# A change to a kernel

A Trainium2 kernel in raw Bass. Each change is traced through the code before it is run; then its result is given, and at the end why.

## The inputs

From the reference program:

~~~python
D_MODEL = 2048
BATCH = 1
SEQ = 512
DEPTH = 2
ROPE_THETA = 10000.0
ROPE_DIM = 64
Q_BLOCK = 128
NORM_EPS = 1e-6
NEG_INF = -1e30
DA_HEADS = 4
DA_QK_DIM = 64
DA_V_DIM = 128
DA_WIDTH = DA_HEADS * DA_V_DIM
DA_SUBLN_EPS = 1e-5
SW_HEADS = 16
SW_KV_HEADS = 2
SW_HEAD_DIM = 64
SW_WINDOW = 128
SW_WIDTH = SW_HEADS * SW_HEAD_DIM
SW_KV_WIDTH = SW_KV_HEADS * SW_HEAD_DIM
MLA_HEADS = 4
MLA_NOPE_DIM = 128
MLA_ROPE_DIM = 64
MLA_V_DIM = 128
MLA_Q_RANK = 512
MLA_KV_RANK = 512
MLA_WIDTH = MLA_HEADS * MLA_V_DIM
D_MIX = DA_WIDTH + SW_WIDTH + MLA_WIDTH
IN_SPLITS = (
    2 * DA_HEADS * DA_QK_DIM, 2 * DA_HEADS * DA_QK_DIM, DA_WIDTH, DA_WIDTH,
    SW_WIDTH, SW_KV_WIDTH, SW_KV_WIDTH, SW_WIDTH,
    MLA_Q_RANK, MLA_KV_RANK, MLA_ROPE_DIM, MLA_WIDTH,
)
D_IN = 5952
DEPTH_2 = 1
D_MIX_2 = D_MODEL
POOL_WIDTH = D_MIX_2 // 2
SSM_WIDTH = D_MIX_2 - POOL_WIDTH
POOL_WINDOWS = (2, 4, 8, 16)
N_POOL_GROUPS = len(POOL_WINDOWS)
POOL_GROUP = POOL_WIDTH // N_POOL_GROUPS
def setup_inputs(seed=0):
    out = dict(first_inputs(seed))
    for name, value in second_inputs(seed + 1).items():
        if name != "x":
            out[name + "_2"] = value
    return out
def setup_inputs(seed=0):
    import zlib
    import numpy as np
    out = dict(_drawn_inputs(seed))
    spreads = {}
    factors = {'diff_subln_w': 2.817,
     'sink_logits': 4.522,
     'mla_q_norm_w': 8.0,
     'mla_kv_norm_w': 8.0,
     'norm_gain_2': 8.0,
     'pool_scale_2': 23.295,
     'a_re_2': 64.0,
     'a_im_2': 62.968,
     'log_dt_2': 64.0,
     'b_re_2': 64.0,
     'b_im_2': 64.0,
     'c_re_2': 64.0,
     'c_im_2': 64.0,
     'final_gain_2': 7.711,
     'p_2': 8.0,
     'w_ple_2': 8.0,
     'w_ple_gate_2': 8.0}
    for name, (base, spread) in spreads.items():
        noise = np.random.default_rng([zlib.crc32(name.encode()), seed]).standard_normal(out[name].shape)
        drawn = base * np.exp(spread * noise) if base else spread * noise
        out[name] = __import__('jax').numpy.asarray(drawn.astype(out[name].dtype))
    for name, factor in factors.items():
        out[name] = (out[name] * factor).astype(out[name].dtype)
    return out
~~~

## The kernel

This version passes the check below. Parts that the changes do not touch are left out, as marked.

~~~python
from contextlib import ExitStack
import numpy as np
import concourse.bass as bass
from concourse import mybir
F32 = mybir.dt.float32
F32R = mybir.dt.float32r
BF16 = mybir.dt.bfloat16
I32 = mybir.dt.int32
ALU = mybir.AluOpType
ACT = mybir.ActivationFunctionType
AX = mybir.AxisListType.X
P = 128
T = 512
TT = T // P
D = 2048
KT = D // P
LAYERS = 2
RING = 4
# ... lines 19 to 28 left out
CHUNKS = T // 2
# ... lines 30 to 32 left out
CONST = {"ident": 0, "perm": 128, "mask": 256, "block": 512, "invf": 514, "icnt": 515, "end": 515 + 64}
# ... lines 34 to 36 left out
SSM_COLS = 3330
# ... lines 38 to 103 left out
class Chain:
    def __init__(self, eng, sem):
        self.eng, self.sem, self.n, self.i, self.per = eng, sem, 0, None, 0
    def link(self, ins):
        ins.then_inc(self.sem, 1)
        self.n += 1
        self.eng.wait_ge(self.sem, self.n if self.i is None else self.i * self.per + self.n)
    def mark(self, ins):
        ins.then_inc(self.sem, 1)
# ... lines 113 to 121 left out
def build_program(nc, x, positions, w_in, w_uq, w_ukv, w_out, p_2, w_in_2, w_pool_2, w_glu_2, w_out_2, w_ple_2,
                  w_ple_gate_2, params, ssm_params, consts, out):
    at, UNITS, ROUNDS = plan_units()
    with ExitStack() as ctx:
# ... lines 126 to 131 left out
        tiles = sb("tiles", [P, KT, T])
# ... lines 133 to 137 left out
        att = sb("att", [P, 9216])
# ... lines 139 to 141 left out
        cst = sb("cst", [P, CONST["end"]])
# ... lines 143 to 147 left out
        tiles_flat = tiles[:, :, :].rearrange("p k n -> p (k n)")
# ... lines 149 to 159 left out
        wide = att[:, 0:8192].rearrange("p (k n) -> p k n", k=KT)
# ... lines 161 to 176 left out
        ab_st = tiles_flat[:, 0:2048].rearrange("p (k r n) -> p k r n", k=8, r=2)
        ca_st = tiles_flat[:, 2048:4096].rearrange("p (k r n) -> p k r n", k=8, r=2)
        cb_st = cst[:, 256:512].rearrange("p (k n) -> p k n", k=8)
        gates_p = att[:, 4096:8192].rearrange("p (k n) -> p k n", k=8)
        tanh_s = [cos_t, sin_t]
# ... lines 182 to 191 stand in the diff
            return 2 + min(30, 30 * (m + 1) // STEPS)
        gemm_ps = ctx.enter_context(nc.psum_tensor("gemm_ps", [P, 2, T], F32))
# ... lines 194 to 196 left out
        x_dram = nc.dram_tensor("x_scratch", [P, KT, T], F32).ap()
        gate_dram = nc.dram_tensor("gate_scratch", [P, KT, T], F32).ap()
        raw_in = [sem(f"raw_in{i}") for i in range(RING)]
        whi_done = sem("whi_done")
        wlo_done = sem("wlo_done")
        mm_done = sem("mm_done")
        bank_taken = [sem("bank0_taken"), sem("bank1_taken")]
# ... lines 204 to 217 left out
        gates_in, x_back, x_out = sem("gates_in"), sem("x_back"), sem("x_out")
        xnew = sem("xnew")
# ... lines 220 to 226 left out
        ssm_in, ssm_tp, ssm_tpc = sem("ssm_in"), sem("ssm_tp"), sem("ssm_tpc")
# ... lines 228 to 237 left out
        for l in range(LAYERS):
            order += [f"cq{l}", f"ckv{l}", f"post{l}", f"x{l + 1}"]
        order += ["fin"]
        NORMS = {k: i for i, k in enumerate(order)}
# ... lines 242 to 246 left out
        def unit_end(key, units):
            return 2 * RING + 2 * (at[key][0] + units)
        ATT_ITEMS = 48
        FIRST = {"C": 0, "A": 16, "B": 32}
        SCALE = {"A": 64 ** -0.5, "B": 64 ** -0.5, "C": 192 ** -0.5}
# ... lines 252 to 259 stand in the diff
        for l in range(LAYERS):
            for key, t0 in (("cg", 12), ("ag", 0), ("bg0", 4), ("bg1", 8)):
                for r in range(2):
                    gate_rounds.append(at[(key, l)][1] + r)
# ... lines 264 to 267 left out
        def _(sp):
            def slot_free(u):
                sp.wait_ge(wlo_done, u + 1)
            def load(u, slot, dst, src, inc=32):
                sp.dma_start(dst, src).then_inc(raw_in[slot], inc)
            def wide_cols(key, w, col0, pairs):
                u0 = at[key][0]
                with sp.Fori(0, pairs) as i:
                    for j in range(4):
                        slot_free(u0 + i * 4 + j)
                        load(None, j, w_raw[:, j], w[:, j * UK:(j + 1) * UK, bass.ds(i * UC + col0, UC)])
            for l in range(LAYERS):
# ... lines 280 to 283 left out
                u0 = at[("ckr", l)][0]
                for j in range(4):
                    slot_free(u0 + j)
                    for half in range(2):
                        load(None, j, w_raw[:, j, :, half * 64:half * 64 + 64],
                             w[:, j * UK:(j + 1) * UK, C_KR:C_KR + 64], 16)
                u0 = at[("uq", l)][0]
# ... lines 291 to 302 left out
                u0 = at[("ukv", l)][0]
# ... lines 304 to 319 left out
            u0 = at[("wp", 0)][0]
            for g in range(4):
                slot_free(u0 + g)
                load(None, g, w_raw[:, g, 0:2], w_pool_2[0, g].rearrange("(k p) f -> p k f", p=P))
            wg = w_glu_2[0].rearrange("(k p) f -> p k f", p=P)
            u0 = at[("glu", 0)][0]
            with sp.Fori(0, 4) as i:
                for h in range(2):
                    for j in range(2):
                        slot_free(u0 + i * 4 + 2 * h + j)
                        for half in range(2):
                            load(None, 2 * h + j, w_raw[:, 2 * h + j, :, half * 128:half * 128 + 128],
                                 wg[:, j * UK:(j + 1) * UK, bass.ds(i * 256 + (h * 128 + 1024 - half * 1024), 128)], 16)
            wide_cols(("wo2", 0), w_out_2[0].rearrange("(k p) f -> p k f", p=P), 0, 8)
            wp = w_ple_2[0].rearrange("(k p) f -> p k f", p=P)
            u0 = at[("ple", 0)][0]
            with sp.Fori(0, 2) as i:
                for j in range(4):
                    slot_free(u0 + i * 4 + j)
                    load(None, j, w_raw[:, j, 0:2], wp[:, :, bass.ds(i * 1024 + j * 256, 256)])
            wide_cols(("pleg", 0), w_ple_gate_2[0].rearrange("(k p) f -> p k f", p=P), 0, 8)
            out_t = out[0].rearrange("(t p) d -> p t d", p=P)
            for c in range(4):
# ... lines 343 to 349 stand in the diff
            pool.nop().then_inc(wlo_done, RING)
            with pool.Fori(0, UNITS // RING) as i:
                for s in range(RING):
                    pool.wait_ge(whi_done, i * RING + (s + 1))
# ... lines 354 to 356 left out
        def _(act):
            own = Chain(act, act_own)
            split_to = [0]
            def split_one(u, slot, turn):
                act.wait_ge(raw_in[slot], turn * 32 + 32)
                act.wait_ge(mm_done, u * 2 + 2)
                act.copy(w_hi[:, slot], w_raw[:, slot]).then_inc(whi_done, 1)
            def split_until(u):
                a, b = split_to[0], min(u, UNITS)
                while a < b and (a % RING or b - a < 2 * RING):
                    split_one(a, a % RING, a // RING)
                    a += 1
                if b > a:
                    n = (b - a) // RING
                    with act.Fori(0, n) as i:
                        for s in range(RING):
                            split_one(i * RING + (a + s), s, i + a // RING)
                    a += n * RING
                    while a < b:
                        split_one(a, a % RING, a // RING)
                        a += 1
                split_to[0] = max(split_to[0], b)
            def through(key, units):
                split_until(at[key][0] + units + RING)
# ... lines 381 to 432 left out
            def attention(l, br, key, g0):
                u0 = at[key][0]
                for m in range(LAST):
                    if m in GATES_AT:
                        for f in range(2):
                            gate_step(g0 + GATES_AT[m], f)
# ... lines 439 to 441 left out
                        pt_step(l, br, m - 2)
                    if m < 16 and br == "B":
# ... lines 444 to 451 stand in the diff
            def param(dst, src):
                nonlocal n_par
# ... lines 454 to 461 left out
            for i, t in enumerate((sin_t, cos_t)):
# ... lines 463 to 465 left out
            split_until(RING)
            for kt in range(KT):
# ... lines 468 to 472 left out
                act.activation(act_hi[:, kt], tiles[:, kt], ACT.Copy, scale=C("pre", kt)).then_inc(hi_done, 1)
                if kt == 1:
# ... lines 475 to 481 stand in the diff
                root(f"cq{l}")
                for kt in range(4):
# ... lines 484 to 487 left out
                through(("ckv", l), 8)
# ... lines 489 to 494 left out
                for r in range(2):
                    through(("cg", l), 4 * r + 4)
# ... lines 497 to 499 left out
                through(("ukv", l), 4)
                attention(l, "C", ("ag", l), g + 2)
                through(("av", l), 8)
                attention(l, "A", ("bg0", l), g + 4)
                through(("bq", l), 4)
                act.wait_ge(sub_var, l + 1)
                act.activation(att[:, 2048:4096], att[:, 2048:4096], ACT.Sqrt).then_inc(sub_sqrt, 1)
                through(("bkv", l), 4)
                attention(l, "B", ("bg1", l), g + 6)
                split_until(at[("wo", l)][0] + RING)
# ... lines 510 to 514 left out
                act.dma_start(wide, gate_dram[:, :, :]).then_inc(gates_in, 16)
                for kt in range(KT):
                    act.wait_ge(y_ready, KT * l + kt + 1)
# ... lines 518 to 524 stand in the diff
                for kt in range(KT):
                    act.wait_ge(xnew, KT * l + kt + 1)
                    act.wait_ge(mm_done, unit_end(("wo", l), 32))
                    act.activation(act_hi[:, kt], tiles[:, kt], ACT.Copy,
# ... lines 529 to 540 stand in the diff
            through(("si", 0), 5)
            act.wait_ge(ssm_e0, 1)
            act.activation(rows[:, 0], rows[:, 0], ACT.Exp).then_inc(ssm_exp, 1)
            act.activation(rows[:, 2], rows[:, 1], ACT.Sin, scale=0.5)
            act.activation(rows[:, 3], rows[:, 3], ACT.Sin).then_inc(ssm_exp, 1)
            through(("si", 0), 16)
# ... lines 547 to 554 left out
            def gates_out(r):
                act.wait_ge(ssm_tp, 5)
                if r:
                    act.wait_ge(gate_out, 16 * (8 * LAYERS + r))
# ... lines 559 to 563 left out
                act.wait_ge(gates_in, 16 * LAYERS)
                act.dma_start(gate_dram[:, 2 * r:2 * r + 2, :], gate_raw[:, :, :]).then_inc(gate_out, 16)
            u0 = at[("sg", 0)][0]
            rounds_out = 0
            trig(0)
            for m in range(STEPS):
                while 4 * rounds_out + 4 <= units_by(m):
                    split_until(u0 + 4 * rounds_out + 4 + RING)
# ... lines 572 to 581 left out
            act.wait_ge(gate_out, 16 * 8 * (LAYERS + 1))
            act.wait_ge(gelu_in, 9)
            act.wait_ge(ssm_y, STEPS)
            act.dma_start(att[:, 0:8192].rearrange("p (k n) -> p k n", k=KT), gate_dram[:, :, :]).then_inc(gates_back, 16)
# ... lines 586 to 597 left out
            for r in range(4):
                through(("pi", 0), 4 * r + 4)
                for h in range(2):
                    for n in (4 * r + 2 * h, 4 * r + 2 * h + 1):
                        gate_tanh_step(n)
                    through(("pi", 0), min(16, 4 * r + 5 + h))
                if r < 2:
                    pool_split_hi(r)
            for h in range(2):
                through(("wp", 0), h + 1)
# ... lines 608 to 611 left out
            through(("wp", 0), 4)
            def split_y2(kt):
                if kt == 0:
                    act.wait_ge(y_ready, 2 * KT + 1)
                if kt == 8:
                    act.wait_ge(y_ready, 2 * KT + 2)
                    act.wait_ge(mm_done, unit_end(("glu", 0), 16))
# ... lines 619 to 629 stand in the diff
            act.dma_start(wide, x_dram[:, :, :]).then_inc(x_back, 16)
            act.dma_start(att[:, 8192:9216].rearrange("p (t d) -> p t d", t=4),
                          p_2[0, 0].rearrange("(t p) d -> p t d", p=P)).then_inc(p_in, 16)
            through(("wo2", 0), 4)
# ... lines 634 to 636 left out
            through(("wo2", 0), 32)
            act.wait_ge(mm_done, unit_end(("wo2", 0), 32))
            for kt in range(KT):
                act.wait_ge(bank_taken[kt % 2], at[("wo2", 0)][1] + kt // 2 + 2)
                act.copy(act_hi[:, kt], tiles[:, kt]).then_inc(hi_done, 1)
                if kt % 2:
                    through(("ple", 0), kt // 2 + 1)
            act.wait_ge(p_in, 16)
            act.wait_ge(pt_tp, 1)
# ... lines 646 to 654 stand in the diff
            for f in range(2):
                act.wait_ge(mm_done, unit_end(("pleg", 0), 31) + f + 1)
# ... lines 657 to 659 left out
            for kt in range(KT):
# ... lines 661 to 664 left out
        def _(dve):
            own = Chain(dve, dve_own)
            tt, ts, stt = dve.tensor_tensor, dve.tensor_scalar, dve.scalar_tensor_tensor
            def round_done(key, last_unit, f):
                dve.wait_ge(mm_done, last_unit * 2 + (2 * RING + 2 * at[key][0] + f + 1))
            def take(f, dst, scale=rstd, ps=gemm_ps):
                if scale is None:
# ... lines 672 to 674 left out
            def lo_part(version, kt, scale):
                dve.wait_ge(hi_done, VERS[version] + kt + 1)
                if scale is None:
                    ins = tt(act_lo[:, kt], tiles[:, kt], act_hi[:, kt].bitcast(F32), ALU.subtract)
                else:
                    ins = stt(act_lo[:, kt], tiles[:, kt], scale, act_hi[:, kt].bitcast(F32), ALU.mult, ALU.subtract)
                ins.then_inc(act_ready, 1)
            def square_sum(first):
                for kt in range(4):
# ... lines 684 to 686 left out
                    else:
                        own.link(tt(sq[:, 1], t, t, ALU.mult))
                        ins = tt(sq[:, 0], sq[:, 0], sq[:, 1], ALU.add)
                        if kt < 3:
                            own.link(ins)
                        else:
                            ins.then_inc(ssq_in, 1)
            def rms(norm, n_feat):
                to = rstd_lat if norm[0] == "c" else rstd[:]
                if norm[0] == "x":
                    dve.wait_ge(sq_used, KT * (int(norm[1:]) + 1))
                else:
                    dve.wait_ge(ssq_out, SSQ[norm])
                ts(to, o_ps[:, 0, :], 1.0 / n_feat, EPS, ALU.mult, ALU.add).then_inc(var_done, 1)
# ... lines 701 to 731 left out
            def max_step(l, br, m):
# ... lines 733 to 751 left out
                else:
# ... lines 753 to 755 left out
                    ts(sm[:, 4:4 + nc_], sm[:, 0:nc_], -SCALE[br], None, ALU.mult).then_inc(maxed, 1)
            def norm_step(l, br, m):
# ... lines 758 to 773 left out
                else:
                    own.link(dve.reciprocal(sm[:, 20:21], sm[:, 8:9]))
                    ts(p0, p0, sm[:, 20:21], None, ALU.mult).then_inc(normed, 1)
# ... lines 777 to 803 left out
            dve.tensor_copy(mask_b[:], cst[:, 384:512]).then_inc(ready, 1)
            dve.wait_ge(par_in, 16 * N_PAR)
            ang, turns = tiles[:, 14], tiles[:, 13]
            own.link(dve.tensor_copy(turns, tiles[:, 15].bitcast(I32)))
            own.link(ts(ang, turns, cst[:, 514:515], None, ALU.mult))
            for i, t in enumerate((sin_t, cos_t)):
                own.link(ts(turns, ang, 1 / TWO_PI, 0.25 * i, ALU.mult, ALU.add))
                own.link(ts(turns, turns, MAGIC, -MAGIC, ALU.add, ALU.add))
                own.link(stt(t[:], turns, -PI_1, ang, ALU.mult, ALU.add))
                own.link(stt(t[:], turns, -PI_2, t[:], ALU.mult, ALU.add))
                own.link(stt(t[:], turns, -PI_3, t[:], ALU.mult, ALU.add))
                own.link(ts(t[:], t[:], i * TWO_PI / 4, PI_SAFE, ALU.add, ALU.min))
                ts(t[:], t[:], -PI_SAFE, None, ALU.max).then_inc(trig_in, 1)
            tt(C("prod", 0, 2)[0:64], C("lam4", 0, 2)[0:64], C("lam4", 2, 2)[0:64], ALU.mult)
            tt(C("prod", 2, 2)[0:64], C("lam4", 4, 2)[0:64], C("lam4", 6, 2)[0:64], ALU.mult).then_inc(lam_sum, 1)
            for l in range(LAYERS):
                ts(C("sub", l), C("sub", l), 1.0 - LAM_INIT[l], None, ALU.mult)
            for kt in range(KT):
# ... lines 822 to 829 left out
            for l in range(LAYERS):
                own.link(ts(C("lam", l), C("lam", l), LAM_INIT[l], None, ALU.add))
# ... lines 832 to 838 stand in the diff
                        take(f, tiles[:, 12 + 2 * r + f], ps=s_ps if r else gemm_ps)
                dve.wait_ge(rcol_tp, l + 1)
# ... lines 841 to 851 left out
                for r, (u, dst) in enumerate(((0, 12), (1, 14), (None, 9))):
                    for f in range(2):
                        round_done(("uq", l), 2 + f if u is None else u, 1 if u is None else f)
# ... lines 855 to 882 left out
                for r in range(2):
                    for t in range(4):
                        round_done(("av", l), 4 * r + 3, t // 2)
                        ins = ts(tiles[:, 8 + t, r * 256:(r + 1) * 256],
                                 gemm_ps[:, t // 2, (t % 2) * 256:(t % 2) * 256 + 256], C("rcol", t), None, ALU.mult)
                        if t % 2:
                            ins.then_inc(bank_taken[t // 2], 1)
# ... lines 890 to 900 left out
                for i, ps in enumerate((s_ps, t_ps)):
                    ins = ts(att[:, 2048 + 1024 * i:3072 + 1024 * i], ps[:, :, :].rearrange("p a n -> p (a n)"),
                             1.0 / 128, SUB_EPS, ALU.mult, ALU.add)
                ins.then_inc(sub_var, 1)
# ... lines 905 to 915 left out
                for t in range(4):
                    ins = ts(v_b[:, t], gemm_ps[:, 1, t * 128:(t + 1) * 128], C("rcol", t), None, ALU.mult)
                ins.then_inc(bank_taken[1], 1)
                rope(l, "B", [tiles[:, 4 + k] for k in range(8)] + [k_b])
                dve.wait_ge(roped, l * ROPE_N + 20)
                for gg in range(2):
                    for half in range(2):
                        ins = dve.tensor_copy(k_dup[64 * half:64 * half + 64, gg], k_b[64 * gg:64 * gg + 64])
                ins.then_inc(kv_dup, 1)
# ... lines 925 to 927 left out
                for kt in range(KT + 1):
                    if kt < KT:
                        tt(tiles[:, kt], tiles[:, kt], wide[:, kt], ALU.mult).then_inc(y_ready, 1)
                    if kt:
                        dve.wait_ge(y_ready, KT * l + kt)
                        lo_part(f"y{l}", kt - 1, 0.5)
                own.link(dve.memset(sq[:, 0], 0.0))
                with dve.Fori(0, 8) as i:
                    own.enter(i, 4)
                    for f in range(2):
                        t = tiles_flat[:, bass.ds(i * 1024 + f * 512, T)]
# ... lines 939 to 947 left out
                pre = [C("pre", 16 + kt) if l == 0 else C("gain2", kt) for kt in range(KT)]
                for kt in range(KT + 1):
                    if kt < KT:
                        own.link(tt(tiles[:, kt], tiles[:, kt], rstd[:], ALU.mult))
                        stt(tiles[:, kt], tiles[:, kt], C("post", 16 * l + kt), wide[:, kt],
                            ALU.mult, ALU.add).then_inc(xnew, 1)
                    if kt:
# ... lines 955 to 977 stand in the diff
            own.link(stt(ang, tmp, -PI_2, ang, ALU.mult, ALU.add))
            own.link(stt(ang, tmp, -PI_3, ang, ALU.mult, ALU.add))
            own.link(ts(tmp, ang, 2 / TWO_PI, None, ALU.mult))
            own.link(ts(f_hi, tmp, 4096.0, MAGIC, ALU.mult, ALU.add))
            own.link(ts(f_hi, f_hi, -MAGIC, 1 / 4096, ALU.add, ALU.mult))
            own.link(tt(f_lo, tmp, f_hi, ALU.subtract))
            own.link(ts(sn, ang, PI_SAFE, -PI_SAFE, ALU.min, ALU.max))
            own.link(tt(den, are, are, ALU.mult))
            own.link(tt(tmp, aim, aim, ALU.mult))
            own.link(tt(den, den, tmp, ALU.add))
            dve.reciprocal(den, den).then_inc(ssm_e0, 1)
            dve.wait_ge(ssm_e0, 1)
            dve.wait_ge(ssm_exp, 3)
            mag = lre
            own.link(tt(tmp, half, half, ALU.mult))
# ... lines 993 to 1000 stand in the diff
            own.link(tt(q_re, q_re, den, ALU.mult))
# ... lines 1002 to 1014 stand in the diff
            own.link(tt(bb[:, 0], bb[:, 0], bt, ALU.subtract))
            own.link(tt(bb[:, 1], b_raw[:, 1], qc[0], ALU.mult))
            own.link(tt(bt, b_raw[:, 0], qc[1], ALU.mult))
# ... lines 1018 to 1024 stand in the diff
            own.link(tt(ab[:, 0], bb[:, 0], ac[0], ALU.mult))
            own.link(tt(bt, bb[:, 1], ac[1], ALU.mult))
            own.link(tt(ab[:, 0], ab[:, 0], bt, ALU.subtract))
            own.link(tt(ab[:, 1], bb[:, 1], ac[0], ALU.mult))
            own.link(tt(bt, bb[:, 0], ac[1], ALU.mult))
            own.link(tt(ab[:, 1], ab[:, 1], bt, ALU.add))
            dve.wait_ge(ssm_tpc, 2)
            for i, ps in enumerate((s_ps, t_ps)):
                ins = dve.tensor_copy(att[:, 1024 * i:1024 * i + 1024], ps[:, :, :].rearrange("p a n -> p (a n)"))
            ins.then_inc(ssm_tp, 1)
            take_inputs(2)
            dve.wait_ge(ssm_tpc, 3)
            for i, ps in enumerate((s_ps, t_ps)):
                for r in range(2):
                    for g in range(2):
                        src = ps[:, :, :].rearrange("p a (t r q g c) -> p (a t) r q g c", t=2, r=2, q=4, g=2)[:, :, r, :, g, :]
                        dst = c_st[:, 4 * i:4 * i + 4].rearrange("p t r (q g c) -> p t r q g c", q=4, g=2)[:, :, r, :, g, :]
# ... lines 1042 to 1048 stand in the diff
                  for r in range(2)]
            own.link(tt(ca4[0], c4[0], a4[0], ALU.mult))
            own.link(tt(ct, c4[1], a4[1], ALU.mult))
            own.link(tt(ca4[0], ca4[0], ct, ALU.add))
            take_inputs(3)
            own.link(tt(ca4[1], c4[1], a4[0], ALU.mult))
            own.link(tt(ct, c4[0], a4[1], ALU.mult))
            own.link(tt(ca4[1], ca4[1], ct, ALU.subtract))
            dve.wait_ge(ssm_tpc, 4)
# ... lines 1058 to 1064 stand in the diff
                ins = dve.tensor_copy(tiles_flat[:, 1024 * i:1024 * i + 1024], ps[:, :, :].rearrange("p a n -> p (a n)"))
            ins.then_inc(ssm_tp, 1)
            one = ones[:, 0:1].broadcast_to([P, CHUNKS])
            own.link(dve.tensor_tensor_scan(chunk_no, one, one, -1.0, ALU.mult, ALU.add))
            HALVES = [slice(h * CHUNKS, (h + 1) * CHUNKS) for h in range(2)]
            def angles(n):
                c, s = cs_sn[n % 2]
                last = [None, None]
                def op(h, ins):
                    last[h] = own.mark(ins)
                def after(h):
                    own.wait(last[h])
                for stage in range(7):
                    for h, v in enumerate(HALVES):
# ... lines 1079 to 1081 left out
                        if stage == 0:
                            op(h, ts(s[:, v], chunk_no, t_hi, MAGIC, ALU.mult, ALU.add))
                        elif stage == 1:
                            op(h, ts(s[:, v], s[:, v], -MAGIC, None, ALU.add))
# ... lines 1086 to 1089 left out
                        elif stage == 4:
                            op(h, ts(c[:, v], s[:, v], MAGIC, -MAGIC, ALU.add, ALU.add))
# ... lines 1092 to 1095 left out
            def state_step(n):
# ... lines 1097 to 1111 left out
                for z in (z_re, z_im):
                    if z is z_im:
                        dve.wait_ge(bu_read, n + 1)
                    for h, v in enumerate(HALVES):
                        mag = scol[:, 0, 2 * n + h:2 * n + h + 1].broadcast_to([P, CHUNKS])
# ... lines 1117 to 1175 left out
            for r in range(4):
# ... lines 1177 to 1183 left out
                for f in range(2):
                    dve.wait_ge(bank_taken[f], at[("pi", 0)][1] + r + 2)
                    pool_tile(r * 2 + f)
                    for n in (4 * r + 2 * f, 4 * r + 2 * f + 1):
                        dve.wait_ge(gate_tanh, 16 * LAYERS + n + 1)
# ... lines 1189 to 1211 left out
            for r in range(8):
# ... lines 1213 to 1217 left out
                ins = tt(tiles[:, 8 + r], tiles[:, 8 + r], gates_s[:, r], ALU.mult)
                if r == 7:
                    ins.then_inc(y_ready, 1)
# ... lines 1221 to 1223 left out
            dve.wait_ge(x_back, 16 * (LAYERS + 1))
            def add_residual(i):
                for f in range(2):
                    round_done(("wo2", 0), i * 4 + 3, f)
                    at_k = bass.ds(i * 1024 + f * 512, T)
                    tt(tiles_flat[:, at_k], gemm_ps[:, f, :], wide_flat[:, at_k], ALU.add).then_inc(bank_taken[f], 1)
# ... lines 1230 to 1246 left out
            with dve.Fori(0, 8) as i:
                own.enter(i, 6)
                for f in range(2):
                    at_k = bass.ds(i * 1024 + f * 512, T)
                    w, t = wide_flat[:, at_k], tiles_flat[:, at_k]
# ... lines 1252 to 1260 left out
            for kt in range(KT):
                stt(tiles[:, kt], tiles[:, kt], C("fgain", kt), rstd[:], ALU.mult, ALU.mult).then_inc(fin_scaled, 1)
        @block.tensor
        def _(pe):
# ... lines 1265 to 1268 left out
                pe.matmul(ps, left_hi, right_lo, start=False, stop=False, skip_group_check=True)
                return pe.matmul(ps, left_lo, right_hi, start=False, stop=last, skip_group_check=True)
# ... lines 1271 to 1276 stand in the diff
                        for k in range(nk):
                            st, en = first and k == 0, last and k == nk - 1
# ... lines 1279 to 1287 left out
                    if len(banks) == 1:
                        mm.then_inc(mm_done, 2)
                    elif jobs:
# ... lines 1291 to 1293 left out
            PAIR = [[cols(0)], [cols(128)]]
            V_PAIR = [[("t", 2 * b + t, 0, 256, 256 * t) for t in range(2)] for b in range(2)]
            def one_pair(key, p, j, op=wide_op, banks=PAIR, turn=0, ps=gemm_ps):
                u0, r0 = at[key]
                unit(p * 4 + (u0 + j), j, [p + r0, p + r0] if ps is gemm_ps else None, banks, op,
                     (j + turn) % 4 * UK, UK, j == 0, j == 3, ps)
            def ready_tiles(version, n):
                pe.wait_ge(act_ready, VERS[version] + n)
            def pairs(key, n, first=0, version=None, banks=PAIR, turn=0):
                with pe.Fori(first, n) as i:
                    for j in range(4):
                        if version:
                            ready_tiles(version, 4 * j + 4)
                        one_pair(key, i, j, banks=banks, turn=turn)
# ... lines 1308 to 1310 left out
            def x_square(v, kt):
                pe.wait_ge(sq_done, KT * v + kt + 1)
                pe.matmul(o_ps[:, 0, :], ones[:], sq[:, kt % 2], start=kt == 0, stop=kt == KT - 1).then_inc(sq_used, 1)
            def rope(l, br, views):
                for k, (t, sems) in enumerate(views):
# ... lines 1316 to 1390 left out
                mm.then_inc(pv_done, 1)
            def attention(l, br, key):
# ... lines 1393 to 1404 stand in the diff
            x_tok = att[:, 0:8192].rearrange("p (t d) -> p t d", t=TT)
            for kt in range(KT):
# ... lines 1407 to 1419 left out
                if kt % 4 == 1 and kt > 4:
                    ready_tiles("x0", kt - 1)
                    one_pair(("cq", 0), 0, kt // 4 - 1)
            x_square(0, KT - 1)
            ready_tiles("x0", KT)
            one_pair(("cq", 0), 0, 3)
            for l in range(LAYERS):
                if l == 0:
                    pe.wait_ge(lam_exp, 1)
                for j in range(4) if l else ():
# ... lines 1430 to 1432 left out
                    one_pair(("cq", l), 0, j)
# ... lines 1434 to 1440 left out
                u0, r0 = at[("ckr", l)]
# ... lines 1442 to 1445 left out
                u0, r0 = at[("uq", l)]
# ... lines 1447 to 1450 left out
                pe.wait_ge(wlo_done, u0 + 3 + RING + 1)
# ... lines 1452 to 1469 left out
                u0, r0 = at[("ukv", l)]
# ... lines 1471 to 1487 left out
                for j in range(4):
                    one_pair(("bq", l), 0, j)
# ... lines 1490 to 1496 left out
                for j in range(4):
                    one_pair(("bkv", l), 0, j, banks=[[cols(0)], [("t", t, 128, 128, 128 * t) for t in range(4)]])
# ... lines 1499 to 1508 left out
            for j in range(4):
                for kt in range(4 * j, 4 * j + 4):
                    x_square(LAYERS, kt)
                ready_tiles(f"x{LAYERS}", 4 * j + 4)
                one_pair(("si", 0), 0, j)
# ... lines 1514 to 1526 stand in the diff
                        ps = (s_ps if k < 4 else t_ps)[:, k % 4 // 2, (k % 2) * 256 + r * 128:(k % 2) * 256 + r * 128 + 128]
                        mm = pe.transpose(ps, c_raw[:, r, k].rearrange("p d n -> p (d n)") if v == 1 else bd[:, r, k], ident)
                mm.then_inc(ssm_tpc, 1)
            for v in range(2):
                pe.wait_ge(ssm_tp, 2 + v)
                state_rows(v)
                for j in range(4):
                    one_pair(("si", 0), 2 + v, j)
            pe.wait_ge(ssm_tp, 4)
            for n in range(32):
                k, q = n // 4, n % 4
                for r in range(2):
                    mm = pe.matmul(o_ps[32 * q:32 * q + 32, 0, 32 * k:32 * k + 32], bd[:, r, k, 32 * q:32 * q + 32],
                                   c_st[:, k, r, 32 * q:32 * q + 32], start=r == 0, stop=r == 1)
            mm.then_inc(ssm_tpc, 1)
            for j in range(2):
                one_pair(("sg", 0), 0, j)
# ... lines 1544 to 1595 left out
            u0, r0 = at[("wp", 0)]
# ... lines 1597 to 1599 left out
            u0, r0 = at[("glu", 0)]
# ... lines 1601 to 1617 left out
            u0, r0 = at[("ple", 0)]
# ... lines 1619 to 1651 left out
~~~

## The check

Each version is built for the chip and then run in the instruction-level simulator with its race detector on. The run must end, and the outputs must be finite and agree with the reference within bounds. A version can fail by a data race, a semaphore race, a deadlock, NaN or inf, wrong values, a read of memory that it has not written, or a refusal by the build. The simulator fills memory that was never written with NaN and refuses most reads of bytes that still belong to an earlier tile.

## Change 1, to the kernel above

~~~diff
--- before.py
+++ after.py
@@ -182,10 +182,13 @@
         gates_s = att[:, 0:4096].rearrange("p (k n) -> p k n", k=8)
         wide_flat = att[:, 0:8192]
         scol = sb("scol", [P, 7, 32])
-        b_raw = tiles_flat[:, 0:1024].rearrange("p (r k c) -> p r k c", r=2, k=32)
-        c_raw = tiles_flat[:, 1024:3072].rearrange("p (r k d n) -> p r k d n", r=2, k=8, d=2)
-        a_rows = tiles_flat[0:32, 3072:3328].rearrange("p (r n) -> p r n", r=2)
-        dt_rows = tiles_flat[0:32, 3328:3330]
+        SSM_AT = 4096
+        b_raw = att[:, SSM_AT:SSM_AT + 1024].rearrange("p (r k c) -> p r k c", r=2, k=32)
+        c_raw = att[:, SSM_AT + 1024:SSM_AT + 3072].rearrange("p (r k d n) -> p r k d n", r=2, k=8, d=2)
+        a_rows = att[0:32, SSM_AT + 3072:SSM_AT + 3328].rearrange("p (r n) -> p r n", r=2)
+        dt_rows = att[0:32, SSM_AT + 3328:SSM_AT + 3330]
+        rows = att[0:32, 7680:9216].rearrange("p (k n) -> p k n", k=12)
+        bd = tiles_flat[:, 0:2048].rearrange("p (r k n) -> p r k n", r=2, k=8)
         out_tok = wide_flat.rearrange("p (t d) -> p t d", t=TT)
         STEPS = 16
         def units_by(m):
@@ -252,8 +255,8 @@
         def item(l, br, m):
             return l * ATT_ITEMS + FIRST[br] + m, m // 4, m % 4
         LAST = 16 + 4
-        UNIT_AT = {0: 0, 2: 1, 5: 2, 7: 3, 10: 4, 12: 5, 15: 6, 17: 7}
-        GATES_AT = {8: 0, 18: 1}
+        HALF_AT = {h + h // 6: h for h in range(16)}
+        GATES_AT = {9: 0, 18: 1}
         ROPES = {"C": 0, "A": 3, "B": 11}
         ROPE_N = 20
         gate_rounds, gate_tile = [], []
@@ -343,7 +346,7 @@
                 sp.wait_ge(fin_ev, 4 * c + 4)
                 sp.dma_start(out_t[:, :, c * 512:(c + 1) * 512], out_tok[:, :, c * 512:(c + 1) * 512]).then_inc(fin_out, 16)
             sp.wait_ge(fin_out, 64)
-            sp.wait_ge(x_out, 16 * (LAYERS + 1))
+            sp.wait_ge(x_out, 32 * (LAYERS + 1))
             sp.wait_ge(gate_out, 16 * 8 * (LAYERS + 1))
         @block.gpsimd
         def _(pool):
@@ -444,8 +447,8 @@
                         exp_step(l, br, m)
                     if m - 1 in GATES_AT:
                         gate_store(g0 + GATES_AT[m - 1])
-                    if m in UNIT_AT:
-                        split_until(u0 + UNIT_AT[m] + 1 + RING)
+                    if m in HALF_AT and HALF_AT[m] % 2:
+                        split_until(u0 + HALF_AT[m] // 2 + 1 + RING)
             act.dma_start(cst[:, :], consts).then_inc(cst_in, 16)
             pos_i = tiles[:, 15, :].bitcast(I32)
             n_par = 0
@@ -475,7 +478,8 @@
                     act.wait_ge(lam_mm, 1)
                     act.activation(C("elam", 0, 4), s_ps[:, 0, 0:4], ACT.Exp).then_inc(lam_exp, 1)
             act.wait_ge(tok_ev, KT)
-            act.dma_start(x_dram[:, :, :], tiles[:, :, :]).then_inc(x_out, 16)
+            for half in range(2):
+                act.dma_start(x_dram[:, 8 * half:8 * half + 8, :], tiles[:, 8 * half:8 * half + 8, :]).then_inc(x_out, 16)
             root("x0")
             for l in range(LAYERS):
                 through(("cq", l), 8)
@@ -518,7 +522,7 @@
                     act.wait_ge(mm_done, unit_end(("bg1", l), 8))
                     act.activation(act_hi[:, kt], tiles[:, kt], ACT.Copy, scale=0.5).then_inc(hi_done, 1)
                 act.wait_ge(y_ready, KT * (l + 1))
-                act.wait_ge(x_out, 16 * (l + 1))
+                act.wait_ge(x_out, 32 * (l + 1))
                 act.dma_start(wide, x_dram[:, :, :]).then_inc(x_back, 16)
                 through(("wo", l), 32)
                 root(f"post{l}")
@@ -529,12 +533,10 @@
                                    scale=C("pre", 16 + kt) if l == 0 else C("gain2", kt)).then_inc(hi_done, 1)
                     act.wait_ge(sq_used, KT * (l + 1) + kt - 1)
                     act.activation(sq[:, kt % 2], tiles[:, kt], ACT.Square).then_inc(sq_done, 1)
-                act.wait_ge(xnew, KT * (l + 1))
-                act.dma_start(x_dram[:, :, :], tiles[:, :, :]).then_inc(x_out, 16)
+                    if kt % 8 == 7:
+                        act.dma_start(x_dram[:, kt - 7:kt + 1, :], tiles[:, kt - 7:kt + 1, :]).then_inc(x_out, 16)
                 root(f"x{l + 1}")
-            act.wait_ge(x_out, 16 * (LAYERS + 1))
-            act.dma_start(tiles_flat[:, 0:SSM_COLS], ssm_params).then_inc(ssm_in, 16)
-            rows = att[0:32, 8192:9216].rearrange("p (k n) -> p k n", k=8)
+            act.dma_start(att[:, SSM_AT:SSM_AT + SSM_COLS], ssm_params).then_inc(ssm_in, 16)
             through(("si", 0), 4)
             act.wait_ge(ssm_in, 16)
             act.activation(dt_rows, dt_rows, ACT.Exp).then_inc(ssm_exp, 1)
@@ -619,11 +621,12 @@
                 act.activation(act_hi[:, (kt + 8) % 16], tiles[:, kt], ACT.Copy,
                                scale=0.5 if kt < 8 else 0.25).then_inc(hi_done, 1)
             for r in range(8):
-                through(("glu", 0), 2 * r + 2)
+                through(("glu", 0), 2 * r + 1)
                 act.wait_ge(mm_done, unit_end(("glu", 0), 2 * r + 1) + 1)
                 if r:
                     act.wait_ge(bank_taken[1], at[("glu", 0)][1] + r + 1)
                 act.activation(tanh2, gemm_ps[:, 0, :], ACT.Tanh, scale=0.5).then_inc(bank_taken[0], 1)
+                through(("glu", 0), 2 * r + 2)
                 split_y2(r)
             for kt in range(8, KT):
                 split_y2(kt)
@@ -646,9 +649,11 @@
             split_until(at[("pleg", 0)][0] + RING)
             with act.Fori(0, 7) as i:
                 u0, r0 = at[("pleg", 0)]
-                for s in range(RING):
+                for s in range(RING - 1):
                     split_one(i * RING + (u0 + RING + s), s, i + (u0 + RING) // RING)
                 for f in range(2):
+                    if f:
+                        split_one(i * RING + (u0 + 2 * RING - 1), RING - 1, i + (u0 + RING) // RING)
                     act.wait_ge(mm_done, i * 8 + (unit_end(("pleg", 0), 3) + f + 1))
                     act.wait_ge(pleg_tanh, i * 2 + (f + 1))
                     act.activation(sq[:, f], gemm_ps[:, f, :], ACT.Tanh, scale=0.5).then_inc(bank_taken[f], 1)
@@ -832,7 +837,7 @@
             for l in range(LAYERS):
                 if l:
                     rms(f"x{l}", D)
-                dve.wait_ge(x_out, 16 * (l + 1))
+                dve.wait_ge(x_out, 32 * (l + 1))
                 for r in range(2):
                     for f in range(2):
                         round_done(("cq", l), 4 * r + 3, f)
@@ -955,23 +960,19 @@
                         dve.wait_ge(xnew, KT * l + kt)
                         lo_part(f"x{l + 1}", kt - 1, pre[kt - 1])
             rms(f"x{LAYERS}", D)
-            dve.wait_ge(x_out, 16 * (LAYERS + 1))
-            rows = att[0:32, 8192:9216].rearrange("p (k n) -> p k n", k=8)
-            rows2 = att[0:32, 4096:5120].rearrange("p (k n) -> p k n", k=8)
-            lre, ang, half, sn, tmp, f_hi, f_lo = rows[:, 0], rows[:, 1], rows[:, 2], rows[:, 3], rows[:, 4], rows[:, 5], rows[:, 6]
-            n_re, n_im, den, q_re, q_im, dec, f_re, mag2 = (rows2[:, k] for k in range(8))
+            lre, ang, half, sn, tmp, f_hi, f_lo, n_re, n_im, den, q_re, q_im = (rows[:, k] for k in range(12))
             def take_inputs(r):
                 for f in range(2):
                     round_done(("si", 0), 4 * r + 3, f)
                     take(f, tiles[:, 8 + 2 * r + f], ps=s_ps if r == 1 else gemm_ps)
+            dve.wait_ge(x_out, 32 * (LAYERS + 1))
             take_inputs(0)
             dve.wait_ge(ssm_exp, 1)
             are, aim = a_rows[:, 0], a_rows[:, 1]
             own.link(ts(are, are, -1e-4, None, ALU.min))
             for g in range(2):
-                own.link(ts(dec[:, 64 * g:64 * g + 64], are[:, 64 * g:64 * g + 64], dt_rows[:, g:g + 1], None, ALU.mult))
+                own.link(ts(lre[:, 64 * g:64 * g + 64], are[:, 64 * g:64 * g + 64], dt_rows[:, g:g + 1], None, ALU.mult))
                 own.link(ts(ang[:, 64 * g:64 * g + 64], aim[:, 64 * g:64 * g + 64], dt_rows[:, g:g + 1], None, ALU.mult))
-            own.link(dve.tensor_copy(lre, dec))
             own.link(ts(tmp, ang, 1 / TWO_PI, None, ALU.mult))
             own.link(ts(tmp, tmp, MAGIC, -MAGIC, ALU.add, ALU.add))
             own.link(stt(ang, tmp, -PI_1, ang, ALU.mult, ALU.add))
@@ -993,8 +994,7 @@
             own.link(stt(tmp, tmp, -2.0, mag, ALU.mult, ALU.mult))
             own.link(stt(n_re, mag, -1.0, tmp, ALU.add, ALU.add))
             own.link(tt(n_im, mag, sn, ALU.mult))
-            own.link(ts(f_re, n_re, 1.0, None, ALU.add))
-            own.link(tt(mag2, mag, mag, ALU.mult))
+            own.link(tt(half, mag, mag, ALU.mult))
             own.link(tt(q_re, n_re, are, ALU.mult))
             own.link(tt(tmp, n_im, aim, ALU.mult))
             own.link(tt(q_re, q_re, tmp, ALU.add))
@@ -1002,13 +1002,14 @@
             own.link(tt(q_im, n_im, are, ALU.mult))
             own.link(tt(tmp, n_re, aim, ALU.mult))
             own.link(tt(q_im, q_im, tmp, ALU.subtract))
+            own.link(ts(n_re, n_re, 1.0, None, ALU.add))
             tt(q_im, q_im, den, ALU.mult).then_inc(ssm_tp, 1)
             take_inputs(1)
             dve.wait_ge(ssm_tpc, 1)
             own.link(dve.tensor_copy(scol[:, :, :], t_ps[:, 0, 0:224].rearrange("p (k n) -> p k n", k=7)))
-            bb = att[:, 5120:6144].rearrange("p (r k c) -> p r k c", r=2, k=32)
-            bt = att[:, 4096:4608].rearrange("p (k c) -> p k c", k=32)
-            bd = att[:, 6144:8192].rearrange("p (r k g c) -> p r k g c", r=2, k=32, g=2)
+            bb = tiles_flat[:, 2048:3072].rearrange("p (r k c) -> p r k c", r=2, k=32)
+            bt = tiles_flat[:, 3072:3584].rearrange("p (k c) -> p k c", k=32)
+            bd_g = tiles_flat[:, 0:2048].rearrange("p (r k g c) -> p r k g c", r=2, k=32, g=2)
             qc = [scol[:, 3 + r, :].unsqueeze(2).broadcast_to([P, 32, 16]) for r in range(2)]
             own.link(tt(bb[:, 0], b_raw[:, 0], qc[0], ALU.mult))
             own.link(tt(bt, b_raw[:, 1], qc[1], ALU.mult))
@@ -1018,7 +1019,7 @@
             own.link(tt(bb[:, 1], bb[:, 1], bt, ALU.add))
             for r in range(2):
                 for g in range(2):
-                    ins = ts(bd[:, r, :, g, :], bb[:, r], cst[:, 512 + g:513 + g], None, ALU.mult)
+                    ins = ts(bd_g[:, r, :, g, :], bb[:, r], cst[:, 512 + g:513 + g], None, ALU.mult)
             ins.then_inc(ssm_tp, 1)
             ab = att[:, 8192:9216].rearrange("p (r k c) -> p r k c", r=2, k=32)
             ac = [scol[:, 5 + r, :].unsqueeze(2).broadcast_to([P, 32, 16]) for r in range(2)]
@@ -1042,7 +1043,7 @@
                         ins = ts(dst, src, cst[:, 512 + g:513 + g], 1.0 - 2.0 * r, ALU.mult, ALU.mult)
             ins.then_inc(ssm_tp, 1)
             dve.wait_ge(ssm_tp, 4)
-            ct = att[:, 5120:6144].rearrange("p (k q c) -> p k q c", k=8, q=4)
+            ct = att[:, 4096:5120].rearrange("p (k q c) -> p k q c", k=8, q=4)
             c4 = [c_st[:, :, r].rearrange("p k (q c) -> p k q c", q=4) for r in range(2)]
             ca4 = [ca_st[:, :, r].rearrange("p k (q c) -> p k q c", q=4) for r in range(2)]
             a4 = [scol[:, 5 + r, :].rearrange("p (k q) -> p k q", q=4).unsqueeze(3).broadcast_to([P, 8, 4, 32])
@@ -1058,7 +1059,7 @@
             dve.tensor_copy(cst[:, 256:512], o_ps[:, 0, 0:256])
             for r in range(2):
                 for g in range(2):
-                    ins = ts(bd[:, r, :, g, :], ab[:, r], cst[:, 512 + g:513 + g], None, ALU.mult)
+                    ins = ts(bd_g[:, r, :, g, :], ab[:, r], cst[:, 512 + g:513 + g], None, ALU.mult)
             ins.then_inc(ssm_tp, 1)
             dve.wait_ge(ssm_tpc, 5)
             for i, ps in enumerate((s_ps, t_ps)):
@@ -1271,6 +1272,8 @@
             def unit(u, slot, rnd, banks, op, k0, nk, first, last, ps=gemm_ps):
                 pe.wait_ge(wlo_done, u + (RING + 1))
                 for f, jobs in enumerate(banks):
+                    if jobs is None:
+                        continue
                     if first and jobs and rnd is not None:
                         pe.wait_ge(bank_taken[f], rnd[f] + 1)
                     for n, job in enumerate(jobs):
@@ -1393,12 +1396,13 @@
                 for m in range(LAST):
                     if m < 16:
                         score_step(l, br, m)
+                    if m in HALF_AT:
+                        p, j, f = HALF_AT[m] // 8, HALF_AT[m] // 2 % 4, HALF_AT[m] % 2
+                        one_pair(key, p, j, banks=[PAIR[0], None] if f == 0 else [None, PAIR[1]])
                     if 2 <= m < 18:
                         tp_step(l, br, m - 2)
                     if 3 <= m < 19:
                         pv_step(l, br, m - 3)
-                    if m in UNIT_AT:
-                        one_pair(key, UNIT_AT[m] // 4, UNIT_AT[m] % 4)
             pe.nop().then_inc(mm_done, 2 * RING)
             pe.wait_ge(cst_in, 16)
             pe.wait_ge(ready, 1)
@@ -1514,13 +1518,9 @@
             for j in range(4):
                 one_pair(("si", 0), 1, j, ps=s_ps)
             pe.wait_ge(ssm_tp, 1)
-            rows = att[0:32, 8192:9216].rearrange("p (k n) -> p k n", k=8)
-            rows2 = att[0:32, 4096:5120].rearrange("p (k n) -> p k n", k=8)
-            for k, r in enumerate((rows2[:, 7], rows[:, 5], rows[:, 6], rows2[:, 3], rows2[:, 4], rows2[:, 6],
-                                   rows2[:, 1])):
+            for k, r in enumerate(rows[:, v] for v in (2, 5, 6, 10, 11, 7, 8)):
                 mm = pe.transpose(t_ps[:, 0, 32 * k:32 * k + 32], r, ident[0:32, 0:32])
             mm.then_inc(ssm_tpc, 1)
-            bd = att[:, 6144:8192].rearrange("p (r k n) -> p r k n", r=2, k=8)
             def state_rows(v):
                 for k in range(8):
                     for r in range(2):
~~~

### Trace

1. Hunks in order.
- SSM views: `b_raw`, `c_raw`, `a_rows`, `dt_rows` go from `tiles_flat` to `att[4096:7426]`. `rows` becomes 12 rows at `att[0:32, 7680:9216]`. `bd` becomes `tiles_flat[0:2048]`.
- `HALF_AT` replaces `UNIT_AT`; a gate moves from m=8 to m=9.
- x stores: two DMAs each, `x_out` counts 32 per store. The layer store moves inside the kt loop, and ACT's wait on `x_out` before the parameter load goes.
- GLU and pleg: splits are moved around the tanh steps.
- DVE: `x_out` wait moves below `rms`; `rows2`, `dec`, `f_re`, `mag2` vanish; `bb`, `bt`, `bd_g`, `ct` move.
- PE: `unit` skips `None`, attention runs half units, the transposes take new rows.

2. Does the parameter load overwrite live `att` data? It writes columns 4096 to 4096+3330=7426. The last users are DVE's `stt(... wide[:, kt] ...)` with `.then_inc(xnew, 1)`. At l=1, kt=15 ACT waits `xnew` for 16+16=32, so every read of `wide` has finished. DVE had to hold the `x_back` data before those reads, so that DMA has landed as well. `rows` starts at 7680, above 7426. Closed.

3. Is the store ordered? At kt=7 ACT has waited `xnew` = 16l+8, covering tiles 0..7; at kt=15, tiles 8..15. The old contents of `x_dram` were read by the `x_back` load, which precedes `xnew`. Two DMAs share `x_out`; the Trainium skill's DMA page warns that a partial count on a shared semaphore proves nothing. Each printed wait is 32*(l+1): 32, 64, 96, the full sum of everything issued by then. The next stores need later `xnew` values, which DVE produces after passing its own wait, so no other increment can meet it. Closed.

4. Removed wait: who now keeps `tiles` from being overwritten during the last store? DVE waits `x_out` 96 before `take_inputs(0)` (tiles 8..11), and `bd_g`, `bb`, `bt` come later. Between `rms` and the wait only views are made. Readers on ACT (Square) are covered by `rms` waiting `sq_used`, which follows `sq_done`; the copy into `act_hi` precedes each Square, and `lo_part` waits `hi_done`. ACT's last `x_dram` load inherits the order: it waited `ssm_e0`, signalled after DVE's 96. Closed.

5. Row values. Unpacking gives lre 0, ang 1, half 2, sn 3, tmp 4, f_hi 5, f_lo 6, n_re 7, n_im 8, den 9, q_re 10, q_im 11. ACT still writes rows 0, 2, 3. Old transpose order: mag2, f_hi, f_lo, q_re, q_im, f_re, n_im; new (2,5,6,10,11,7,8) agrees, provided row 2 holds mag² and row 7 holds n_re+1. `tt(half, mag, mag)` follows the last read of `half` in `tt(tmp, half, half)`. The +1 on `n_re` follows `tt(tmp, n_re, aim)`, its last read as n_re, and is linked before the `ssm_tp` increment. `lre` written directly equals the former copy of `dec`. Values hold.

6. Does a moved scratch buffer collide?
- `bb` tiles_flat 2048:3072, `bt` 3072:3584, `bd` 0:2048: disjoint.
- `ab` at att 8192:9216 overlaps rows 4..11. DVE has waited `ssm_tpc` 1, after the transposes.
- `ca_st` (2048:4096) overlays `bb` and `bt`; its writes come after the linked `ab` operations.
- `ct` att 4096:5120 overlays `b_raw`, last read for `bb`. `c_raw` at 5120:7168 is untouched by it.
- `ab_st` (0:2048) overwrites `bd` after `wait_ge(ssm_tpc, 5)`. By the printed counts the rows, bd, c and the o_ps matmuls make 1 to 4, so 5 is the second transpose of `bd`; that PE line is left out, but its place is fixed by `ssm_tp` 5. The rewrite through `bd_g` follows `ssm_tpc` 4, after the matmuls that read `bd`.

Each reuse has a wait. The later gate buffer's address is left out; `gates_out` waits `ssm_tp` 5, by which time `b_raw`, `c_raw` and `ct` are finished.

7. Half units. h maps 0..5 to m 0..5, 6..11 to 7..12, 12..15 to 14..17. `[PAIR[0], None]` runs f=0 and `[None, PAIR[1]]` f=1, with `len(banks)` still 2, so each half takes the two-bank path. Lines 1291 to 1293 are left out; the existing waits on +f+1 imply one increment per bank, so a unit still totals 2 in order. The `None` test precedes the bank wait, and the `first` half of each bank keeps its own `bank_taken` wait.

8. Can PE and ACT stop each other?
- m=1: ACT splits u0+4, needing unit u0, whose second half is at PE m=1 after `score_step(1)`. Unit u0 was split earlier by `through`'s +RING.
- m=8: ACT splits u0+7, needing half 7. PE issues it after score 8 and before `tp_step(6)`; ACT's `exp_step` 8 already needs score 8.
- m=9: PE half 8 waits `bank_taken[0]` from DVE's `gate_take` at m=9. ACT reaches its own gate step after its m=8 work: `pt_step(6)`, fed by PE's `tp_step(6)` at m=8, already issued. The gate needs halves 0..7, last at m=8. Half 9 at m=10 gets bank 1 from the same `gate_take`.
- m=17: half 15 needs unit u0+7, split at ACT m=8, and ACT's split after it waits only for that half. Gate m=18 and its store at m=19 fit LAST=20.

No cycle appears. The two accumulations sit in gemm banks, apart from the banks of `s_ps` that the scores write, so interleaved scores do not clear their bits.

9. GLU. At r=0 `through(...,1)` splits unit 4, needing unit 0 only; units 0 and 1 are already split. The tanh waits for f=0 of unit 1, then unit 5 is split before `split_y2`. At r=7 the target is 16 as before. ACT reads bank 0 while PE may write bank 1, which the skill's PSUM page allows as different banks.

10. pleg. The old fourth split was unit i*4+u0+4+3; the new one is u0+7, slot 3, same turn. It waits for both banks of unit u0+3, and nothing PE does there needs the new split or bank 1's tanh. Order of `whi_done` is unchanged.

11. No fault stands. The riskiest new access is the parameter load into `att` without the old wait, closed by `act.wait_ge(xnew, KT * l + kt + 1)` at kt=15; the next is the half-unit wait at m=9, closed by half 7 at m=8. The left-out lines of `unit` leave some doubt. A pass is the forecast.

Verdict before the run: it passes the check (chance of passing: 82 in 100).

### Result

The version passed the check.

## Why change 1 passed

A near version failed with a data race:

~~~text
RaceCondition: Single-core race (core 0)
WRITE(tiles) without proper synchronization with prior op READ(tiles) that updates x_out to 48, but this WRITE only waited on x_out >= 32. The prior op is SDMA packets on HWDGE queue of Activation (qActDynamicHW) engines 0,1,2,3,4,5,6,7,8,9,10,11,12,13,14,15 (#29 on engine 0).
Prior Instruction I-3414 : ACT DMACopy wait:S[xnew]>=32 out=[dt.float32@x_scratch_set:[[8192, 128], [1, 8192]]] in=[dt.float32@tiles_set:[[8192, 128], [1, 8192]]] queue=qActDynamicHW mode=Copy oob_is_err=True cce_op=AluOpType.bypass single_packet=False ant_dge_precooked=True  update:S[x_out]+=16
[cut]
~~~

From that version to this one (the hunks that bear on the fault; 5 others are left out):

~~~diff
--- before.py
+++ after.py
@@ -965,4 +966,5 @@
                     round_done(("si", 0), 4 * r + 3, f)
                     take(f, tiles[:, 8 + 2 * r + f], ps=s_ps if r == 1 else gemm_ps)
+            dve.wait_ge(x_out, 32 * (LAYERS + 1))
             take_inputs(0)
             dve.wait_ge(ssm_exp, 1)
@@ -1009,5 +1011,4 @@
             bt = tiles_flat[:, 3072:3584].rearrange("p (k c) -> p k c", k=32)
             bd_g = tiles_flat[:, 0:2048].rearrange("p (r k g c) -> p r k g c", r=2, k=32, g=2)
-            dve.wait_ge(x_out, 16 * (LAYERS + 1))
             qc = [scol[:, 3 + r, :].unsqueeze(2).broadcast_to([P, 32, 16]) for r in range(2)]
             own.link(tt(bb[:, 0], b_raw[:, 0], qc[0], ALU.mult))
~~~

The easiest place to break was DVE's reuse of `tiles` while the l=1 store of x may still read them. The change drops ACT's `x_out` wait before the parameter load and moves DVE's only past view and function definitions, so its place among DVE's instructions stays the same. `dve.wait_ge(x_out, 32 * (LAYERS + 1))`, which is 96, now stands directly before `take_inputs(0)`, whose `take` calls write tiles 8 and 9. The three stores issue two DMAs of 16 each, so 96 is the full total. The former kernel had the same protection as a wait for 48 right after `rms`.

The near version waited for 48 only after the views `bb`, `bt` and `bd_g`, hence after `take_inputs(0)` and `take_inputs(1)`. Its last `x_out` wait before them was 16*(l+1)=32 at l=1. The message fits: I-3414 reads all 8192 columns and brings `x_out` to 48, while a write to `tiles` had waited only for 32. The writer's name is cut; it is likely the first `take` of `take_inputs(0)`. `round_done` there orders matmuls, not the DMA's reads.

The deciding rule, that a DMA's full completion count shows its source free and a lower count does not, comes from the message and the skill's DMA page. Splitting the store is not what cures the race.

On a chip. No chip run of this version is shown, and a pass in the simulator leaves that open.

The trace in hindsight. Step 4 decided it: it found the 96 wait ahead of the first reuse of `tiles`. One detail there is false: "before `take_inputs(0)` (tiles 8..11)". With `8 + 2 * r + f` and r=0 the tiles are 8 and 9; `take_inputs(1)` writes 10 and 11. The conclusion stands. Step 1 is also wrong that DVE's `x_out` wait "moves below `rms`": the former wait already stood directly after `rms`.

Step 11 put the parameter load and the half-unit wait first, whereas the near run broke at the access of step 4.

Steps 2, 6, 7, 8 and 10 rested partly on left-out lines: the `x_back` wait, the second `bd` transpose, the increments in `unit`, the attention step bodies and the end of the pleg loop. The pass settles these doubts for the simulator only.

To carry over. When a semaphore wait that guards a DMA's source is moved or removed, list the first later write to that source on each engine and check that a wait for the DMA's full completion count stands before it.
